# A change to a kernel

A Trainium2 kernel in raw Bass. Each change is traced through the code before it is run; then its result is given, and at the end why.

## The inputs

From the reference program:

~~~python
D_MODEL = 1024
BATCH = 1
SEQ = 1024
DEPTH = 2
GRID_W = 64
CTX_LEN = 256
HEAD_DIM = 64
ROPE_THETA = 10000.0
NORM_EPS = 1e-6
Q_BLOCK = 128
A_HEADS = 4
A_KV_HEADS = 2
B_HEADS = 4
B_QK_DIM = 32
B_V_DIM = 2 * B_QK_DIM
C_HEADS = 8
C_HEAD = 64
C_WIDTH = C_HEADS * C_HEAD
C_DECAY_LORA = 64
C_ICL_LORA = 64
C_GATE_LORA = 128
N_DIR = 2
C_GN_EPS = 64e-5
A_Q = A_HEADS * HEAD_DIM
A_KV = A_KV_HEADS * HEAD_DIM
B_Q = B_HEADS * 2 * B_QK_DIM
B_V = B_HEADS * B_V_DIM
C_SLICE = 3 * C_WIDTH + N_DIR * C_DECAY_LORA + N_DIR * C_ICL_LORA + C_GATE_LORA
IN_SPLITS = (A_Q, A_Q + A_KV, A_Q + 2 * A_KV, A_Q + 2 * A_KV + B_Q, A_Q + 2 * A_KV + 2 * B_Q, A_Q + 2 * A_KV + 2 * B_Q + B_V)
IN_WIDTH = A_Q + 2 * A_KV + 2 * B_Q + B_V + C_SLICE
MIX_WIDTH = A_HEADS * HEAD_DIM + B_HEADS * B_V_DIM + C_WIDTH
N_GROUPS = 4
EXPERTS_PER_GROUP = 8
N_EXPERTS = N_GROUPS * EXPERTS_PER_GROUP
TOP_K = 2
EXPERT_FF = 512
EXPERT_BLOCK = 128
~~~

The reference program's inputs, by name, type and shape:

~~~text
x: float32 [1, 1024, 1024]
c: float32 [1, 1024]
ctx: float32 [1, 256, 1024]
c_ctx: float32 [1024]
w_mod: float32 [2, 1024, 6144]
b_mod: float32 [2, 6144]
g_mix: float32 [2, 1024]
g_ffn: float32 [2, 1024]
w_in: float32 [2, 1024, 3200]
a_q_gain: float32 [2, 64]
a_k_gain: float32 [2, 64]
b_lq1: float32 [2, 32]
b_lk1: float32 [2, 32]
b_lq2: float32 [2, 32]
b_lk2: float32 [2, 32]
b_subln: float32 [2, 64]
c_mu: float32 [2, 1920]
c_w0: float32 [2, 2, 512]
c_w2: float32 [2, 2, 64, 512]
c_a0: float32 [2, 2, 512]
c_a2: float32 [2, 2, 64, 512]
c_g2: float32 [2, 128, 512]
c_k_k: float32 [2, 512]
c_k_a: float32 [2, 512]
c_r_k: float32 [2, 8, 64]
c_ln_w: float32 [2, 512]
c_ln_b: float32 [2, 512]
w_out: float32 [2, 1024, 1024]
r_w_group: float32 [2, 1024, 4]
r_b_group: float32 [2, 4]
r_w_expert: float32 [2, 1024, 32]
r_b_expert: float32 [2, 32]
e_w1: float32 [2, 32, 1024, 512]
e_w3: float32 [2, 32, 1024, 512]
e_w2: float32 [2, 32, 512, 1024]
g_final: float32 [1024]
~~~

## The kernel

This version passes the check below. Parts that the changes do not touch are left out, as marked.

~~~python
from contextlib import ExitStack, contextmanager
import numpy as np
import concourse.bass as bass
from concourse import mybir
F32 = mybir.dt.float32
I32 = mybir.dt.int32
U32 = mybir.dt.uint32
ALU = mybir.AluOpType
ACT = mybir.ActivationFunctionType
AX = mybir.AxisListType
ds = bass.ds
P = 128
D = 1024
DT = D // P
DEPTH = 2
SEQ = 1024
CTX = 256
TOK = SEQ + CTX
NT = TOK // P
CT = CTX // P
LT = SEQ // P
GRID_W = 64
EPS = 1e-6
HD = 64
A_Q, A_KV, B_Q, B_V = 256, 128, 256, 256
ATT = A_Q + 2 * A_KV + 2 * B_Q + B_V
CW = 512
CH = 8
# ... lines 29 to 32 left out
NG, EPG, NE, FF = 4, 8, 32, 512
# ... lines 34 to 36 left out
C = 64
NC_CTX = CTX // C
NC_LAT = SEQ // C
NZ = 2
ST = NZ * CH
PAD_ROWS = TOK + 3
SEGMENTS = {"ctx": (0, CT, 1), "lat": (CTX, LT, CTX + 2)}
def tokens_of(seg):
    return SEGMENTS[seg]
@contextmanager
def phase(nc):
    sems = []
    with ExitStack() as ctx:
        def sb(name, shape, dt=F32):
            return ctx.enter_context(nc.sbuf_tensor(nc_name(name), shape, dt))
        def sem(name):
            s = nc.alloc_semaphore(nc_name(name))
            sems.append(s)
            return s
# ... lines 56 to 62 left out
def rows(ap, start, n=P):
    return ap[ds(start, n), :]
# ... lines 65 to 76 left out
    cb, sb = table(32)
# ... lines 78 to 81 left out
    before = [i[:, None] < i[None, :], i[:, None] > i[None, :]]
# ... lines 83 to 109 left out
        self.gb = nc.dram_tensor("s_gb", [TOK, 2 * CW], F32).ap()
        self.yd = nc.dram_tensor("s_yd", [NZ, TOK, CW], F32).ap()
# ... lines 112 to 119 left out
        cond = sb("cond", [P, 2, DT])
# ... lines 121 to 132 left out
            def _(sp):
                sp.dma_start(cond[:, 0, :], ins["c"].rearrange("o (p t) -> p (o t)", t=DT)).then_inc(cond_in, 16)
                sp.dma_start(cond[:, 1, :], ins["c_ctx"].rearrange("(p t) -> p t", t=DT)).then_inc(cond_in, 16)
                sp.sem_inc(w_used, 2)
                for layer in range(DEPTH):
                    w = ins["w_mod"][layer].rearrange("(p t) n -> p t n", t=DT)
                    with sp.Fori(0, NCH // 2) as i:
                        for b in range(2):
                            n = (i * 2 + b)
                            sp.wait_ge(w_used, n + (1 + layer * NCH))
                            sp.dma_start(wt[b][:], w[:, :, ds(n * NW, NW)]).then_inc(w_in[b], 16)
                            src = ins["b_mod"][layer][ds(n * NW, NW)].partition_broadcast(2)
                            sp.dma_start(bias[b][:], src).then_inc(w_in[b], 16)
            @block.gpsimd
            def _(pool):
                pool.memset(zrow[:], 0.0).then_inc(zeroed, 1)
# ... lines 149 to 166 left out
            def _(dve):
                dve.wait_ge(sig_done, 1)
                dve.tensor_tensor(act[:].rearrange("p t j -> p j t"), cond[:], sig[:], ALU.mult).then_inc(act_done, 1)
                dve.sem_inc(stored, 32)
                for layer in range(DEPTH):
                    with dve.Fori(0, NCH // 2) as i:
                        for b in range(2):
                            n = (i * 2 + b)
                            dve.wait_ge(sums, n + (1 + layer * NCH))
                            dve.wait_ge(stored, (n + (1 + layer * NCH)) * 16)
                            dve.tensor_tensor(res[b][:], ps[0:2, b, :], bias[b][:], ALU.add).then_inc(added, 1)
            @block.tensor
            def _(pe):
                pe.wait_ge(act_done, 1)
                for layer in range(DEPTH):
                    with pe.Fori(0, NCH // 2) as i:
                        for b in range(2):
                            n = (i * 2 + b)
                            pe.wait_ge(w_in[b], (i + 1 + layer * NCH // 2) * 32)
                            if b == 0 and layer == 0:
                                pass
                            for t in range(DT):
                                mm = pe.matmul(ps[0:2, b, :], act[:, t, :], wt[b][:, t, :],
                                               start=(t == 0), stop=(t == DT - 1))
                            mm.then_inc(sums, 1)
                            pe.wait_ge(added, n + (1 + layer * NCH))
                            pe.sem_inc(w_used, 1)
NCK = [(n, min(512, IN_W - n)) for n in range(0, IN_W, 512)]
FIRST = {"ctx": 0, "lat": CT}
def input_projection_phase(nc, net, ps, layer):
    ins = net.ins
    with phase(nc) as (sb, sem):
        w = sb("w", [P, DT, IN_W])
        ident = sb("ident", [P, P])
        gain = sb("gain", [P, D])
        G = sb("G", [P, 2, D])
        S = sb("S", [P, 2, D])
# ... lines 204 to 206 left out
        small = sb("small", [P, 4])
        minus_half = sb("minus_half", [P, 1])
# ... lines 209 to 212 left out
        w_in, c_in, x_in, x_used = sem("w_in"), sem("c_in"), sem("x_in"), sem("x_used")
        mean_done, root_done, h_done = sem("mean_done"), sem("root_done"), sem("h_done")
        hT_ps, hT_done, prod, out_done, stored = (sem(n) for n in ("hT_ps", "hT_done", "prod", "out_done", "stored"))
        with nc.Block() as block:
            @block.sync
            def _(sp):
                sp.dma_start(ident[:], ins["k_ident"]).then_inc(c_in, 16)
                sp.dma_start(gain[:], ins["g_mix"][layer].partition_broadcast(P)).then_inc(c_in, 16)
                for j in range(2):
                    m = net.mod[layer][j]
                    sp.dma_start(S[:, j, :], m[0:D].partition_broadcast(P)).then_inc(c_in, 16)
                    sp.dma_start(G[:, j, :], m[D:2 * D].partition_broadcast(P)).then_inc(c_in, 16)
                sp.sem_inc(x_used, 1)
                for seg in ("ctx", "lat"):
                    r0, n, _ = tokens_of(seg)
                    with sp.Fori(0, n) as i:
                        sp.wait_ge(x_used, i + (1 + FIRST[seg]))
                        sp.dma_start(x[:], rows(net.x, i * P + r0)).then_inc(x_in, 16)
            @block.gpsimd
            def _(pool):
                pool.memset(minus_half[:], -0.5).then_inc(const_set, 1)
                pool.memset(zero[:], 0.0).then_inc(const_set, 1)
                pool.wait_ge(const_set, 2)
                if layer == 0:
                    pool.dma_start(net.ye[NE * P:].rearrange("(b p) n -> p b n", p=P),
                                   zero[:].unsqueeze(1).broadcast_to([P, OVER, D])).then_inc(ye_clear, 16)
                    pool.wait_ge(ye_clear, 16)
                for seg in ("ctx", "lat"):
                    with pool.Fori(0, tokens_of(seg)[1]) as i:
                        pool.wait_ge(mean_done, i + (1 + FIRST[seg]))
                        pool.tensor_tensor(small[:, 3:4], small[:, 1:2], minus_half[:], ALU.pow).then_inc(root_done, 1)
# ... lines 244 to 323 left out
def attention_phase(nc, net, ps, layer):
# ... lines 325 to 327 left out
    tiles_before = {"ctx": 0, "lat": CT if layer < DEPTH - 1 else 0}
    n_tiles = tiles_before["lat"] + LT
    chunks_before = {"ctx": 0, "lat": tiles_before["lat"] * HEADS}
    with phase(nc) as (sb, sem):
        ident = sb("ident", [P, P])
# ... lines 333 to 344 left out
        small = sb("small", [P, 4, 6])
# ... lines 346 to 358 left out
        c_in, v_in, lam_ready, lam_exp = sem("c_in"), sem("v_in"), sem("lam_ready"), sem("lam_exp")
        qk_in, qk_used, mean_done, root_done, qkr_done, qkr_ps, qkt_done = (
            sem(n) for n in ("qk_in", "qk_used", "mean_done", "root_done", "qkr_done", "qkr_ps", "qkt_done"))
        qs_clear, pool_step = sem("qs_clear"), sem("pool_step")
        qs_done, scores, max_done, exp_done, comb_done = (
            sem(n) for n in ("qs_done", "scores", "max_done", "exp_done", "comb_done"))
        chunk_ps, pT_done, pv_done, o_used = sem("chunk_ps"), sem("pT_done"), sem("pv_done"), sem("o_used")
        y_mean, y_root, y_done, stored = sem("y_mean"), sem("y_root"), sem("y_done"), sem("stored")
# ... lines 367 to 370 left out
        with nc.Block() as block:
# ... lines 372 to 589 left out
            def _(pe):
                pe.wait_ge(c_in, 16 * 15)
                pe.sem_inc(qkt_done, 2)
                for seg in ("ctx", "lat"):
                    with pe.Fori(0, tokens_of(seg)[1]) as i:
# ... lines 595 to 597 left out
                        for t in range(QB):
                            tr = pe.transpose(ps[:, t // 4, (t % 4) * P:(t % 4 + 1) * P],
# ... lines 600 to 608 left out
                for seg, kt in parts:
# ... lines 610 to 612 left out
                    with pe.Fori(0, tokens_of(seg)[1]) as i:
                        k = i + (1 + tiles_before[seg])
                        def turn_chunk(h, c):
# ... lines 616 to 618 left out
                            for t in range(n):
                                tr = pe.transpose(ps[:, 6, t * P:(t + 1) * P],
# ... lines 621 to 661 left out
def heads_of(ap, n=CH):
    return ap.rearrange("p (h d) -> p h d", d=HD)
def rwkv_input_phase(nc, net, ps, layer):
    ins = net.ins
    with phase(nc) as (sb, sem):
        ident = sb("ident", [P, P])
# ... lines 668 to 680 left out
        gb = sb("gb", [P, 2, CW])
        st = sb("st", [P, 5, CH])
        c_in, t_in, t_used, pf_done, lt_ps, lt_done = (sem(n) for n in
                                                       ("c_in", "t_in", "t_used", "pf_done", "lt_ps", "lt_done"))
        proj, pre_done, sig_done, ss_done, root_done, outs_done, stored = (
# ... lines 686 to 689 left out
        with nc.Block() as block:
# ... lines 691 to 711 left out
            def _(pool):
                pool.wait_ge(c_in, 160)
                for seg in ("ctx", "lat"):
                    with pool.Fori(0, tokens_of(seg)[1]) as i:
                        k = i + (1 + FIRST[seg])
                        pool.wait_ge(pf_done, k)
                        pool.tensor_tensor(kka[:], K, ka_g[:], ALU.mult).then_inc(pool_done, 1)
                        pool.tensor_tensor(rr[:], R, rk_g[:], ALU.mult).then_inc(pool_done, 1)
                        pool.wait_ge(kd_done, k)
                        pool.tensor_tensor(kd_sum[:], k_out[:, 0, :], k_out[:, 1, :], ALU.add).then_inc(pool_done, 1)
                        pool.wait_ge(pool_done, k * 4 - 1)
                        pool.tensor_tensor(rks[:], rr[:], kd_sum[:], ALU.mult).then_inc(pool_done, 1)
            @block.scalar
            def _(act):
                act.sem_inc(stored, 16 * 7)
                for seg in ("ctx", "lat"):
                    r0, n, _ = tokens_of(seg)
# ... lines 729 to 808 left out
            def _(pe):
                pe.wait_ge(c_in, 160)
                for seg in ("ctx", "lat"):
                    with pe.Fori(0, tokens_of(seg)[1]) as i:
                        k = i + (1 + FIRST[seg])
                        pe.wait_ge(pf_done, k)
                        for t in range(3):
                            tr = pe.transpose(ps[:, 0, t * P:(t + 1) * P],
# ... lines 817 to 825 left out
def scan_phase(nc, net, ps, layer):
    ins = net.ins
    PAIR = 2
    GR = PAIR * NZ
    TOP = LEVELS - 1
    with phase(nc) as (sb, sem):
        ident = sb("ident", [P, P])
# ... lines 833 to 843 left out
        G = sb("G", [P, PAIR, ST, P])
        at = sb("at", [P, 2, GR, CH, C])
        T, TT, YI = (sb(n, [P, GR, CH, C]) for n in ("T", "TT", "YI"))
        X = sb("X", [P, NZ, CH, C])
# ... lines 848 to 850 left out
        pe_step, pool_step = sem("pe_step"), sem("pool_step")
        in_sem = [sem("in_sem%d" % j) for j in range(PAIR)]
        stored = [sem("stored%d" % j) for j in range(PAIR)]
        c_in, ones_set, in_used, cums, ends, exps, end_exp, v_done, scaled = (
            sem(n) for n in ("c_in", "ones_set", "in_used", "cums", "ends", "exps", "end_exp", "v_done", "scaled"))
        turned, rac_done, kbc_done, g_ps, g_done, at_done, tt0_done = (
            sem(n) for n in ("turned", "rac_done", "kbc_done", "g_ps", "g_done", "at_done", "tt0_done"))
        t0_done, y_ps, yi_done, t_ps, t_done, tt_done, tt_ps, top_done = (
            sem(n) for n in ("t0_done", "y_ps", "yi_done", "t_ps", "t_done", "tt_done", "tt_ps", "top_done"))
        x_ps, x_done, u_ps, u_done, out_ps, out_done, s_ps, s_done = (
            sem(n) for n in ("x_ps", "x_done", "u_ps", "u_done", "out_ps", "out_done", "s_ps", "s_done"))
        segs = [("ctx", NC_CTX, 0, 0), ("lat", NC_LAT, CTX, NC_CTX)]
# ... lines 863 to 868 left out
        with nc.Block() as block:
# ... lines 870 to 887 left out
            def _(pool):
# ... lines 889 to 891 left out
                for seg, n, r0, before in segs:
                    with pool.Fori(0, n // PAIR) as i:
# ... lines 894 to 900 left out
                        for l in range(LEVELS):
                            for g in range(GR):
# ... lines 903 to 906 left out
                                elif l > 2:
                                    pool.wait_ge(y_ps, (k - 1) * (TOP * GR) + ((l - 3) * GR + g + 1))
# ... lines 909 to 912 left out
            def _(act):
                for j in range(PAIR):
                    act.sem_inc(stored[j], 32)
                for seg, n, r0, before in segs:
                    with act.Fori(0, n // PAIR) as i:
# ... lines 918 to 932 left out
                        for l in range(1, TOP):
                            for g in range(GR):
                                act.wait_ge(t_ps, (k - 1) * ((TOP - 1) * GR) + ((l - 1) * GR + g + 1))
                                act.activation(T[hi, g], bank(4 + g, hi), ACT.Copy).then_inc(t_done, 1)
                        for g in range(GR):
                            act.wait_ge(tt_ps, (k - 1) * GR + (g + 1))
                            act.activation(TT[hi, g], bank(4 + g, hi), ACT.Copy).then_inc(top_done, 1)
                        for j in range(PAIR):
                            for z in range(NZ):
                                act.wait_ge(x_ps, (k - 1) * 4 + (2 * j + z + 1))
                                act.activation(X[hi, z], bank(z, hi), ACT.Copy).then_inc(x_done, 1)
                            for z in range(NZ):
                                act.wait_ge(u_ps, (k - 1) * 4 + (2 * j + z + 1))
                                act.activation(vu[hi, j, zs(z), :], bank(2 + z, hi), ACT.Copy).then_inc(u_done, 1)
                            act.wait_ge(out_ps, k * PAIR + (j + 1))
                            act.wait_ge(stored[j], k * 32)
                            act.activation(yo[:, j].rearrange("p (z h) c -> p z (h c)", z=NZ), ps[0:C, 6:8, :],
                                           ACT.Copy).then_inc(out_done, 1)
# ... lines 951 to 958 left out
            def _(dve):
# ... lines 960 to 962 left out
                for seg, n, r0, before in segs:
                    with dve.Fori(0, n // PAIR) as i:
# ... lines 965 to 991 left out
                        for l in range(1, LEVELS):
                            for g in range(GR):
                                dve.wait_ge(y_ps, (k - 1) * (TOP * GR) + ((l - 1) * GR + g + 1))
# ... lines 995 to 1007 left out
            def _(pe):
# ... lines 1009 to 1011 left out
                for seg, n, r0, before in segs:
                    with pe.Fori(0, n // PAIR) as i:
# ... lines 1014 to 1030 left out
                        for j in range(PAIR):
                            for half, src in enumerate((rat, kbt)):
# ... lines 1033 to 1040 left out
                                for s in range(ST):
                                    tr = pe.transpose(ps[0:C, 4 * half + s // 4, (s % 4) * P:(s % 4 + 1) * P],
                                                      stc(src, j, s), ident[:])
                                tr.then_inc(turned, 1)
# ... lines 1045 to 1052 left out
                        for l in range(1, LEVELS):
                            for g in range(GR):
# ... lines 1055 to 1064 left out
                                mm.then_inc(y_ps, 1)
# ... lines 1066 to 1077 left out
                        for j in range(PAIR):
# ... lines 1079 to 1090 left out
                            for z in range(NZ):
                                pe.wait_ge(x_done, (k - 1) * 4 + (2 * j + z + 1))
                                pe.wait_ge(top_done, (k - 1) * GR + (NZ * j + z + 1))
                                pe.sem_inc(pe_step, 1)
                                for h in range(CH):
                                    mm = pe.matmul(bank(2 + z, hi)[:, h, :], TT[hi, NZ * j + z, h, :], X[hi, z, h, :],
                                                   start=True, stop=True)
                                mm.then_inc(u_ps, 1)
                            for z in range(NZ):
# ... lines 1100 to 1102 left out
                                for h in range(CH):
                                    s = CH * z + h
                                    mm = pe.matmul(bank(4 + z, slice(0, C))[:, h, :], stc(kbt, j, s), vu[:, j, s, :],
                                                   start=True, stop=True)
                                mm.then_inc(s_ps, 1)
                            pe.wait_ge(out_done, (k - 1) * PAIR + (j + 1))
                            pe.sem_inc(pe_step, 1)
                            for s in range(ST):
                                y = bank(6 + s // CH, slice(0, C))[:, s % CH, :]
                                pe.matmul(y, rac[:, j, s, 0:C], state[:, j, s // CH, s % CH, :], start=True, stop=False)
                                mm = pe.matmul(y, G[:, j, s, 0:C], vu[:, j, s, :], start=False, stop=True)
                            mm.then_inc(out_ps, 1)
# ... lines 1115 to 1122 stand in the diff
        ident = sb("ident", [P, P])
        w = sb("w", [P, DT, D])
        wr = sb("wr", [P, DT, RW])
        br = sb("br", [P, RW])
        rev = sb("rev", [P, RW])
        lnw, lnb = sb("lnw", [P, CW]), sb("lnb", [P, CW])
        gain = sb("gain", [P, D])
        GA, G, S = sb("GA", [P, 2, D]), sb("G", [P, 2, D]), sb("S", [P, 2, D])
        y = sb("y", [P, D])
        y2 = sb("y2", [P, CW])
        gb = sb("gb", [P, 2, CW])
# ... lines 1134 to 1153 stand in the diff
                bc = lambda ap: ap.partition_broadcast(P)
                sp.dma_start(ident[:], ins["k_ident"]).then_inc(c_in, 16)
                sp.dma_start(w[:], ins["w_out"][layer].rearrange("(t p) n -> p t n", p=P)).then_inc(c_in, 16)
                sp.dma_start(wr[:, :, 0:NG], ins["r_w_group"][layer].rearrange("(t p) n -> p t n", p=P)
                             ).then_inc(c_in, 16)
                sp.dma_start(wr[:, :, NG:], ins["r_w_expert"][layer].rearrange("(t p) n -> p t n", p=P)
                             ).then_inc(c_in, 16)
                sp.dma_start(br[:, 0:NG], bc(ins["r_b_group"][layer])).then_inc(c_in, 16)
                sp.dma_start(br[:, NG:], bc(ins["r_b_expert"][layer])).then_inc(c_in, 16)
                sp.dma_start(rev[:], bc(ins["k_rev"])).then_inc(c_in, 16)
                sp.dma_start(lnw[:], bc(ins["c_ln_w"][layer])).then_inc(c_in, 16)
                sp.dma_start(lnb[:], bc(ins["c_ln_b"][layer])).then_inc(c_in, 16)
                sp.dma_start(gain[:], bc(ins["g_ffn"][layer])).then_inc(c_in, 16)
                for j in range(2):
                    m = net.mod[layer][j]
# ... lines 1169 to 1211 stand in the diff
            def _(dve):
                dve.wait_ge(c_in, 16 * NCON)
# ... lines 1214 to 1228 stand in the diff
                        dve.drain()
                        dve.tensor_scalar(st[:, 1, :], st[:, 0, :], -1.0 / HD, None, ALU.mult)
                        dve.drain()
                        dve.tensor_tensor(heads_of(yc), heads_of(yc), b8(1), ALU.add)
                        dve.drain()
                        dve.tensor_tensor(ysq[:], yc, yc, ALU.mult)
                        dve.drain()
                        dve.tensor_reduce(st[:, 0, :], heads_of(ysq[:]), AX.X, ALU.add)
# ... lines 1237 to 1281 stand in the diff
                        def first_largest(v, r, top, out, at):
                            w_ = v.shape[-1]
                            dve.tensor_reduce(r1[:, top:top + 1], v, AX.X, ALU.max)
                            dve.drain()
                            c_ = sel[:, at, 0:w_]
                            dve.scalar_tensor_tensor(c_, v, r1[:, top:top + 1], r, ALU.is_equal, ALU.mult)
                            dve.drain()
                            dve.tensor_reduce(r1[:, top + 1:top + 2], c_, AX.X, ALU.max)
                            dve.drain()
                            dve.tensor_scalar(out, c_, r1[:, top + 1:top + 2], None, ALU.is_equal)
                            dve.drain()
                        pick = sel[:, 1, 0:NG]
                        first_largest(gl, rev[:, 0:NG], 0, pick, 0)
                        dve.tensor_scalar(ex[:, 0, 0:NG], gl, r1[:, 0:1], None, ALU.subtract)
                        dve.tensor_scalar(sel[:, 2, 0:NG], pick, 1.0, BIG, ALU.subtract, ALU.mult)
                        dve.drain()
                        dve.tensor_tensor(el3, el3, sel[:, 2, 0:NG].unsqueeze(2).broadcast_to([P, NG, EPG]), ALU.add)
# ... lines 1299 to 1350 stand in the diff
    n = NT - t0
    with phase(nc) as (sb, sem):
        ident, before, ones = sb("ident", [P, P]), sb("before", [P, P]), sb("ones", [P, P])
        before_e = sb("before_e", [NE, NE])
        e_row = sb("e_row", [P, NE])
        j_row = sb("j_row", [1, OVER])
        both = sb("both", [P, NT, NE])
        rank, place, w = sb("rank", [P, NT, NE]), sb("place", [P, NT, NE]), sb("w", [P, NT, NE])
        count, nov, shift = sb("count", [P, NE]), sb("nov", [P, NE]), sb("shift", [P, NE])
# ... lines 1360 to 1363 left out
        rowf = sb("rowf", [P, NT, 2])
        token = sb("token", [P, NT], I32)
        zero = sb("zero", [P, NB], I32)
        c_in, both_done, rank_ps, nov_done, novT_ps, novT_done, ov_ps, rows_done, cleared, scattered, pool_c = (
            sem(s) for s in ("c_in", "both_done", "rank_ps", "nov_done", "novT_ps", "novT_done", "ov_ps",
                             "rows_done", "cleared", "scattered", "pool_c"))
        with nc.Block() as block:
            @block.sync
            def _(sp):
                sp.dma_start(ident[:], ins["k_ident"]).then_inc(c_in, 16)
                sp.dma_start(before[:], ins["k_before"]).then_inc(c_in, 16)
                sp.dma_start(before_e[:], ins["k_before_e"]).then_inc(c_in, 16)
                sp.dma_start(e_row[:], ins["k_e_row"].partition_broadcast(P)).then_inc(c_in, 16)
                sp.dma_start(j_row[:], ins["k_j_row"].partition_broadcast(1)).then_inc(c_in, 16)
                sp.wait_ge(pool_c, 3)
                sp.dma_start(net.table.rearrange("(p b) o -> p (b o)", p=P), zero[:]).then_inc(cleared, 16)
            @block.gpsimd
            def _(pool):
                pool.memset(ones[:], 1.0).then_inc(pool_c, 1)
                pool.memset(zero[:], 0).then_inc(pool_c, 1)
                pool.iota(token[:], pattern=[[P, NT]], base=0, channel_multiplier=1).then_inc(pool_c, 1)
                pool.wait_ge(pool_c, 3)
                pool.wait_ge(cleared, 16)
                pool.wait_ge(rows_done, 1)
                for t in range(t0, NT):
                    for j in range(2):
                        pool.indirect_dma_start(net.table, bass.IndirectOffsetOnAxis(net.row[:, t, j:j + 1], 0),
                                                token[:, t:t + 1], None).then_inc(scattered, 16)
                pool.wait_ge(scattered, 16 * 2 * n)
# ... lines 1393 to 1440 left out
            def _(pe):
# ... lines 1442 to 1453 left out
                pe.transpose(ps[0:NE, 2, 0:P], nov[:], ident[:]).then_inc(novT_ps, 1)
                pe.wait_ge(novT_done, 1)
                pe.matmul(ps[:, 3, 0:NE], novT[:], before_e[:], start=True, stop=True).then_inc(ov_ps, 1)
def expert_phase(nc, net, ps, layer):
    ins = net.ins
    HF = FF // P
    with phase(nc) as (sb, sem):
        ident = sb("ident", [P, P])
# ... lines 1462 to 1465 left out
        xg = [sb(f"xg{b}", [P, D]) for b in range(2)]
# ... lines 1467 to 1471 left out
        c_in, pool_step, act_step = sem("c_in"), sem("pool_step"), sem("act_step")
# ... lines 1473 to 1475 left out
        x_in = [sem(f"x_in{b}") for b in range(2)]
        stored = [sem(f"stored{b}") for b in range(2)]
        x_ps, xT_done, up, sig, h_done, h_ps, hT_done, down, y_done = (
            sem(n) for n in ("x_ps", "xT_done", "up", "sig", "h_done", "h_ps", "hT_done", "down", "y_done"))
        UP = lambda b: 2 + 2 * b
        XB = lambda b: 6 * b
# ... lines 1482 to 1488 left out
        with nc.Block() as block:
            @block.sync
            def _(sp):
                sp.dma_start(ident[:], ins["k_ident"]).then_inc(c_in, 16)
# ... lines 1493 to 1511 left out
            def _(pool):
                pool.sem_inc(x_ps, 2)
                def pair(i, before):
                    m = i + (1 + before // 2)
                    for b in range(2):
                        q = i * 2 + (b + before + 1)
                        pool.wait_ge(x_ps, q)
                        pool.sem_inc(pool_step, 1)
# ... lines 1520 to 1522 left out
                        pool.sem_inc(pool_step, 1)
                        pool.indirect_dma_start(xg[b][:], None, net.f, bass.IndirectOffsetOnAxis(idx[b][:, 0:1], 0)
                                                ).then_inc(x_in[b], 16)
                pairs(pool, pair)
            @block.scalar
            def _(act):
                for b in range(2):
                    act.sem_inc(stored[b], 16)
                def pair(i, before):
                    m = i + (1 + before // 2)
                    for b in range(2):
                        q = i * 2 + (b + before + 1)
                        act.wait_ge(x_ps, q + 2)
                        act.activation(xT[b][:, 4:8, :], ps[:, XB(b) + 1, :].rearrange("p (t n) -> p t n", n=P),
                                       ACT.Copy).then_inc(xT_done, 1)
# ... lines 1538 to 1545 left out
                    for b in range(2):
# ... lines 1547 to 1549 left out
                        act.activation(yo[b][:], ps[:, UP(b):UP(b) + 2, :], ACT.Copy).then_inc(y_done, 1)
                        act.wait_ge(y_done, q + 2)
                        act.dma_start(rows(net.ye, (i * 2 + (b + before)) * P), yo[b][:]).then_inc(stored[b], 16)
# ... lines 1553 to 1560 left out
            def _(dve):
                def pair(i, before):
                    for b in range(2):
                        dve.wait_ge(x_ps, i * 2 + (b + before + 3))
                        dve.tensor_copy(xT[b][:, 0:4, :], ps[:, XB(b), :].rearrange("p (t n) -> p t n", n=P)
                                        ).then_inc(xT_done, 1)
                    for b in range(2):
                        dve.wait_ge(sig, i * 2 + (b + before + 1))
                        dve.tensor_tensor(sg[b][:], sg[b][:], ps[:, UP(b), :], ALU.mult)
                        dve.drain()
                        dve.tensor_tensor(h[b][:], sg[b][:], ps[:, UP(b) + 1, :], ALU.mult).then_inc(h_done, 1)
                pairs(dve, pair)
            @block.tensor
            def _(pe):
                pe.wait_ge(c_in, 16)
                pe.sem_inc(y_done, 2)
                def pair(i, before):
                    m = i + (1 + before // 2)
                    for b in range(2):
                        pe.wait_ge(x_in[b], m * 16)
                        for t in range(DT):
                            tr = pe.transpose(ps[:, XB(b) + t // 4, (t % 4) * P:(t % 4 + 1) * P],
# ... lines 1583 to 1594 left out
                    for b in range(2):
                        q = i * 2 + (b + before + 1)
                        pe.wait_ge(h_done, q)
                        for t in range(HF):
                            tr = pe.transpose(ps[:, 6 + b, t * P:(t + 1) * P], h[b][:, t:FF:HF], ident[:])
# ... lines 1600 to 1608 left out
def combine_phase(nc, net, ps, layer):
    ins = net.ins
    last = layer == DEPTH - 1
    segs = [("lat", 0)] if last else [("ctx", 0), ("lat", CT)]
    n_all = LT if last else NT
    with phase(nc) as (sb, sem):
        GA = sb("GA", [P, 2, D])
# ... lines 1616 to 1619 left out
        gate = sb("gate", [P, 2])
        small = sb("small", [P, 4])
        c_in, x_in, used, idx_done, y_in, mean_done, root_done, o_done, stored, pool_step = (
            sem(n) for n in ("c_in", "x_in", "used", "idx_done", "y_in", "mean_done", "root_done", "o_done",
                             "stored", "pool_step"))
        with nc.Block() as block:
            @block.sync
            def _(sp):
                for j in range(2):
                    sp.dma_start(GA[:, j, :], net.mod[layer][j][5 * D:6 * D].partition_broadcast(P)).then_inc(c_in, 16)
                sp.dma_start(gain[:], ins["g_final"].partition_broadcast(P)).then_inc(c_in, 16)
                sp.sem_inc(used, 1)
                for seg, before in segs:
                    r0, n, _ = tokens_of(seg)
                    with sp.Fori(0, n) as i:
                        sp.wait_ge(used, i + (1 + before))
                        sp.dma_start(x[:], rows(net.x, i * P + r0)).then_inc(x_in, 16)
            @block.gpsimd
            def _(pool):
                for seg, before in segs:
                    r0, n, _ = tokens_of(seg)
                    with pool.Fori(0, n) as i:
                        k = i + (1 + before)
                        pool.wait_ge(idx_done, k)
                        pool.sem_inc(pool_step, 1)
                        for j in range(2):
                            pool.indirect_dma_start(y[j][:], None, net.ye, bass.IndirectOffsetOnAxis(idx[j][:, 0:1], 0)
                                                    ).then_inc(y_in, 16)
            @block.scalar
            def _(act):
                act.sem_inc(stored, 16)
                for seg, before in segs:
                    r0, n, _ = tokens_of(seg)
                    with act.Fori(0, n) as i:
                        k = i + (1 + before)
                        if last:
                            act.wait_ge(mean_done, k)
                            act.activation(small[:, 2:3], small[:, 1:2], ACT.Sqrt).then_inc(root_done, 1)
                        act.wait_ge(o_done, k)
                        dst = rows(net.out[0], i * P) if last else rows(net.x, i * P + r0)
                        act.dma_start(dst, o[:]).then_inc(stored, 16)
                act.wait_ge(stored, 16 * (n_all + 1))
            @block.vector
            def _(dve):
                dve.wait_ge(c_in, 48)
                for seg, before in segs:
                    r0, n, _ = tokens_of(seg)
# ... lines 1667 to 1719 left out
def build(nc, ins, out):
    net = Net(nc, ins, out)
    with (nc.psum_tensor("ps", [P, 8, 512], F32) as ps_t, nc.sbuf_tensor("chosen", [P, NT, 2, NE], F32) as chosen,
          nc.sbuf_tensor("gate", [P, NT, 2], F32) as gate, nc.sbuf_tensor("row", [P, NT, 2], U32) as row,
          nc.sbuf_tensor("blocks", [1, OVER + 1], I32) as blocks):
        ps = ps_t[:]
        net.chosen, net.gate, net.row, net.blocks = chosen, gate, row, blocks
        steps = [lambda: modulation_phase(nc, net, ps)]
# ... lines 1728 to 1746 left out
~~~

## The check

Each version is built for the chip and then run in the instruction-level simulator with its race detector on. The run must end, and the outputs must be finite and agree with the reference within bounds. A version can fail by a data race, a semaphore race, a deadlock, NaN or inf, wrong values, a read of memory that it has not written, or a refusal by the build. The simulator fills memory that was never written with NaN and refuses most reads of bytes that still belong to an earlier tile. The race detector takes semaphore waits and drains, with what follows from them, as order. Queue order serves between TensorE's matmuls and transposes, except in the row-tile case below; on another engine it does not order a compute instruction's write after an earlier compute instruction's read, whatever the distance. It also counts as data races, when nothing orders them, two engines on one PSUM bank and 32-partition quadrant, reads included; two matmuls from different row tiles of one tiling mode into one bank and quadrant; and two Pool instructions in which different Q7 cores both read or both write the same 16 partitions, the cores being counted from each operand's start partition. A wait on an engine's compute instruction covers its earlier compute instructions. Most reads of SBUF or PSUM bytes last written under another tensor's name are refused, padding included.

## Change 1, to the kernel above

~~~diff
--- before.py
+++ after.py
@@ -1115,8 +1115,8 @@
 def mix_output_phase(nc, net, ps, layer):
     ins = net.ins
     last = layer == DEPTH - 1
-    segs = [("lat", 0)] if last else [("ctx", 0), ("lat", CT)]
-    n_all = LT if last else NT
+    T0 = CT if last else 0
+    n_all = NT - T0
     RW = NG + NE
     BIG = 1e30
     with phase(nc) as (sb, sem):
@@ -1134,20 +1134,32 @@
         ysq = sb("ysq", [P, CW])
         st = sb("st", [P, 6, CH])
         yT, fT = sb("yT", [P, DT, P]), sb("fT", [P, DT, P])
-        x, f, fs = sb("x", [P, D]), sb("f", [P, D]), sb("fs", [P, D])
+        x, f, fs, xg = sb("x", [P, D]), sb("f", [P, D]), sb("fs", [P, D]), sb("xg", [P, D])
         small = sb("small", [P, 4])
+        minus_half = sb("minus_half", [P, CH])
         lg = sb("lg", [P, RW])
         sel = sb("sel", [P, 4, RW])
         r1 = sb("r1", [P, 16])
         ex = sb("ex", [P, 2, NG + 1])
-        c_in, c_ready, y_in, y_used, x_in, x_used, x_stored = (
-            sem(n) for n in ("c_in", "c_ready", "y_in", "y_used", "x_in", "x_used", "x_stored"))
+        c_in, c_ready, y_in, y_free, x_in, x_used, x_stored = (
+            sem(n) for n in ("c_in", "c_ready", "y_in", "y_free", "x_in", "x_used", "x_stored"))
         var_done, root_done, y_done, y_ps, yT_done, prod = (
             sem(n) for n in ("var_done", "root_done", "y_done", "y_ps", "yT_done", "prod"))
         x_done, f_var, f_root, f_done, f_ps, fT_done, lg_ps, f_stored = (
             sem(n) for n in ("x_done", "f_var", "f_root", "f_done", "f_ps", "fT_done", "lg_ps", "f_stored"))
-        diff_done, exp_done = sem("diff_done"), sem("exp_done")
+        diff_done, exp_done, y_mid, y_aff, prod_used, lg_used, pool_step, half_set = (
+            sem(n) for n in ("diff_done", "exp_done", "y_mid", "y_aff", "prod_used", "lg_used", "pool_step", "half_set"))
         NCON = 16
+        def steps(eng, step):
+            lo = max(T0, CT - 1) + 2 + (1 if T0 == 0 else 0)
+            for i in range(T0 - 1, lo):
+                step(i, lambda d, i=i: T0 <= i + d < NT)
+            with eng.Fori(lo, NT - 1) as i:
+                step(i, lambda d: True)
+            for i in range(NT - 1, NT + 3):
+                step(i, lambda d, i=i: T0 <= i + d < NT)
+        def cond(i, d):
+            return 1 if isinstance(i, int) and i + d < CT else 0
         with nc.Block() as block:
             @block.sync
             def _(sp):
@@ -1169,43 +1181,65 @@
                     sp.dma_start(GA[:, j, :], bc(m[2 * D:3 * D])).then_inc(c_in, 16)
                     sp.dma_start(S[:, j, :], bc(m[3 * D:4 * D])).then_inc(c_in, 16)
                     sp.dma_start(G[:, j, :], bc(m[4 * D:5 * D])).then_inc(c_in, 16)
-                sp.sem_inc(y_used, 1)
+                sp.sem_inc(y_free, 1)
                 sp.sem_inc(x_stored, 16)
-                for seg, before in segs:
-                    r0, n, _ = tokens_of(seg)
-                    with sp.Fori(0, n) as i:
-                        k = i + (1 + before)
-                        r = i * P + r0
-                        sp.wait_ge(y_used, k)
-                        sp.dma_start(y[:, 0:CW], rows(net.y, r)[:, 0:CW]).then_inc(y_in, 16)
-                        sp.dma_start(y[:, CW:D], rows(net.yd[0], r)).then_inc(y_in, 16)
-                        sp.dma_start(y2[:], rows(net.yd[1], r)).then_inc(y_in, 16)
-                        sp.dma_start(gb[:].rearrange("p j c -> p (j c)"), rows(net.gb, r)).then_inc(y_in, 16)
-                        sp.wait_ge(x_stored, k * 16)
-                        sp.wait_ge(x_used, k)
-                        sp.dma_start(x[:], rows(net.x, r)).then_inc(x_in, 16)
+                with sp.Fori(T0, NT) as t:
+                    k = t + (1 - T0)
+                    r = t * P
+                    sp.wait_ge(y_free, k)
+                    sp.dma_start(y[:, 0:CW], rows(net.y, r)[:, 0:CW]).then_inc(y_in, 16)
+                    sp.dma_start(y[:, CW:D], rows(net.yd[0], r)).then_inc(y_in, 16)
+                    sp.dma_start(y2[:], rows(net.yd[1], r)).then_inc(y_in, 16)
+                    sp.dma_start(gb[:].rearrange("p j c -> p (j c)"), rows(net.gb, r)).then_inc(y_in, 16)
+                    sp.wait_ge(x_stored, k * 16)
+                    sp.wait_ge(x_used, k)
+                    sp.dma_start(x[:], rows(net.x, r)).then_inc(x_in, 16)
+            @block.gpsimd
+            def _(pool):
+                pool.memset(minus_half[:], -0.5).then_inc(half_set, 1)
+                pool.wait_ge(half_set, 1)
+                pool.wait_ge(c_in, 16 * NCON)
+                def step(i, tile):
+                    k = i + (1 - T0)
+                    if tile(-1):
+                        pool.wait_ge(f_var, k - 1)
+                        pool.sem_inc(pool_step, 1)
+                        pool.tensor_tensor(small[:, 2:3], small[:, 1:2], minus_half[:, 0:1], ALU.pow).then_inc(f_root, 1)
+                    if tile(1):
+                        pool.wait_ge(var_done, k + 1)
+                        pool.sem_inc(pool_step, 1)
+                        pool.tensor_tensor(st[:, 3, :], st[:, 2, :], minus_half[:], ALU.pow).then_inc(root_done, 1)
+                        yc = y[:, CW:D]
+                        pool.wait_ge(y_mid, k + 1)
+                        pool.tensor_tensor(yc, yc, lnw[:], ALU.mult).then_inc(y_aff, 1)
+                        pool.wait_ge(y_aff, k * 3 + 1)
+                        pool.tensor_tensor(yc, yc, lnb[:], ALU.add).then_inc(y_aff, 1)
+                        pool.wait_ge(y_aff, k * 3 + 2)
+                        pool.tensor_tensor(yc, yc, gb[:, 1, :], ALU.add).then_inc(y_aff, 1)
+                        pool.wait_ge(y_aff, k * 3 + 3)
+                        pool.tensor_tensor(yc, yc, gb[:, 0, :], ALU.mult).then_inc(y_done, 1)
+                steps(pool, step)
             @block.scalar
             def _(act):
                 act.sem_inc(f_stored, 16)
-                for seg, before in segs:
-                    r0, n, _ = tokens_of(seg)
-                    with act.Fori(0, n) as i:
-                        k = i + (1 + before)
-                        act.wait_ge(var_done, k)
-                        act.activation(st[:, 3, :], st[:, 2, :], ACT.Sqrt).then_inc(root_done, 1)
-                        act.wait_ge(y_ps, k * 2)
-                        act.activation(yT[:, 4:8, :], ps[:, 1, :].rearrange("p (t n) -> p t n", n=P),
-                                       ACT.Copy).then_inc(yT_done, 1)
-                        act.wait_ge(x_done, k)
-                        act.dma_start(rows(net.x, i * P + r0), x[:]).then_inc(x_stored, 16)
-                        act.wait_ge(f_var, k)
-                        act.activation(small[:, 2:3], small[:, 1:2], ACT.Sqrt).then_inc(f_root, 1)
-                        act.wait_ge(f_ps, k * 2)
-                        act.activation(fT[:, 4:8, :], ps[:, 5, :].rearrange("p (t n) -> p t n", n=P),
-                                       ACT.Copy).then_inc(fT_done, 1)
-                        act.dma_start(rows(net.f, i * P + r0), f[:]).then_inc(f_stored, 16)
-                        act.wait_ge(diff_done, k)
+                def step(i, tile):
+                    k = i + (1 - T0)
+                    if tile(-1):
+                        act.wait_ge(x_done, k - 1)
+                        act.dma_start(rows(net.x, (i - 1) * P), x[:]).then_inc(x_stored, 16)
+                        act.wait_ge(f_ps, k - 1)
+                        act.activation(fT[:], ps[:, 4:6, :].rearrange("p b (t n) -> p (b t) n", n=P), ACT.Copy
+                                       ).then_inc(fT_done, 1)
+                        act.dma_start(rows(net.f, (i - 1) * P), f[:]).then_inc(f_stored, 16)
+                    if tile(1):
+                        act.wait_ge(y_ps, k + 1)
+                        act.activation(yT[:], ps[:, 0:2, :].rearrange("p b (t n) -> p (b t) n", n=P), ACT.Copy
+                                       ).then_inc(yT_done, 1)
+                        act.sem_inc(y_free, 1)
+                    if tile(-2):
+                        act.wait_ge(diff_done, k - 2)
                         act.activation(ex[:, 1, :], ex[:, 0, :], ACT.Exp).then_inc(exp_done, 1)
+                steps(act, step)
                 act.wait_ge(f_stored, 16 * (n_all + 1))
                 act.wait_ge(x_stored, 16 * (n_all + 1))
             @block.vector
@@ -1214,15 +1248,25 @@
                 for j in range(2):
                     dve.scalar_tensor_tensor(G[:, j, :], G[:, j, :], 1.0, gain[:], ALU.add, ALU.mult)
                 dve.sem_inc(x_used, 1)
-                for seg, before in segs:
-                    r0, n, _ = tokens_of(seg)
-                    j = 1 if seg == "ctx" else 0
-                    with dve.Fori(0, n) as i:
-                        k = i + (1 + before)
-                        tile = i + r0 // P
-                        yc = y[:, CW:D]
-                        b8 = lambda q: st[:, q, :].unsqueeze(2).broadcast_to([P, CH, HD])
-                        dve.wait_ge(y_in, k * 64)
+                b8 = lambda q: st[:, q, :].unsqueeze(2).broadcast_to([P, CH, HD])
+                yc = y[:, CW:D]
+                def step(i, tile):
+                    k = i + (1 - T0)
+                    j = cond(i, -1)
+                    if tile(-1):
+                        dve.wait_ge(prod, k - 1)
+                        dve.tensor_tensor(xg[:], ps[:, 2:4, :], GA[:, j, :].rearrange("p (a n) -> p a n", a=2), ALU.mult
+                                          ).then_inc(prod_used, 1)
+                        dve.drain()
+                        dve.wait_ge(x_in, (k - 1) * 16)
+                        dve.tensor_tensor(x[:], x[:], xg[:], ALU.add).then_inc(x_done, 1)
+                        dve.drain()
+                        dve.scalar_tensor_tensor(fs[:], x[:], 1.0, x[:], ALU.mult, ALU.mult, accum_out=small[:, 0:1])
+                        dve.drain()
+                        dve.tensor_scalar(small[:, 1:2], small[:, 0:1], 1.0 / D, EPS, ALU.mult, ALU.add
+                                          ).then_inc(f_var, 1)
+                    if tile(1):
+                        dve.wait_ge(y_in, (k + 1) * 64)
                         dve.tensor_tensor(yc, yc, y2[:], ALU.add)
                         dve.drain()
                         dve.tensor_reduce(st[:, 0, :], heads_of(yc), AX.X, ALU.add)
@@ -1237,45 +1281,33 @@
                         dve.drain()
                         dve.tensor_scalar(st[:, 2, :], st[:, 0, :], 1.0 / HD, GN_EPS, ALU.mult, ALU.add
                                           ).then_inc(var_done, 1)
-                        dve.wait_ge(root_done, k)
-                        dve.reciprocal(st[:, 4, :], st[:, 3, :])
-                        dve.drain()
-                        dve.tensor_tensor(heads_of(yc), heads_of(yc), b8(4), ALU.mult)
-                        dve.drain()
-                        dve.tensor_tensor(yc, yc, lnw[:], ALU.mult)
-                        dve.drain()
-                        dve.tensor_tensor(yc, yc, lnb[:], ALU.add)
-                        dve.drain()
-                        dve.tensor_tensor(yc, yc, gb[:, 1, :], ALU.add)
-                        dve.drain()
-                        dve.tensor_tensor(yc, yc, gb[:, 0, :], ALU.mult).then_inc(y_done, 1)
-                        dve.wait_ge(y_ps, k * 2)
-                        dve.tensor_copy(yT[:, 0:4, :], ps[:, 0, :].rearrange("p (t n) -> p t n", n=P)
-                                        ).then_inc(yT_done, 1)
-                        dve.sem_inc(y_used, 1)
-                        dve.wait_ge(prod, k)
-                        dve.tensor_tensor(fs[:], ps[:, 2:4, :], GA[:, j, :].rearrange("p (a n) -> p a n", a=2), ALU.mult)
-                        dve.drain()
-                        dve.wait_ge(x_in, k * 16)
-                        dve.tensor_tensor(x[:], x[:], fs[:], ALU.add).then_inc(x_done, 1)
-                        dve.drain()
-                        dve.scalar_tensor_tensor(fs[:], x[:], 1.0, x[:], ALU.mult, ALU.mult, accum_out=small[:, 0:1])
-                        dve.drain()
-                        dve.tensor_scalar(small[:, 1:2], small[:, 0:1], 1.0 / D, EPS, ALU.mult, ALU.add
-                                          ).then_inc(f_var, 1)
-                        dve.wait_ge(f_root, k)
-                        dve.reciprocal(small[:, 3:4], small[:, 2:3])
-                        dve.drain()
-                        dve.scalar_tensor_tensor(fs[:], x[:], small[:, 3:4], G[:, j, :], ALU.mult, ALU.mult)
-                        dve.drain()
-                        dve.wait_ge(f_stored, k * 16)
+                    if tile(-1):
+                        dve.wait_ge(f_root, k - 1)
+                        dve.scalar_tensor_tensor(fs[:], x[:], small[:, 2:3], G[:, j, :], ALU.mult, ALU.mult)
+                        dve.drain()
+                        dve.sem_inc(x_used, 1)
+                        dve.wait_ge(f_stored, (k - 1) * 16)
+                        if tile(-2):
+                            dve.wait_ge(f_ps, k - 2)
                         dve.tensor_tensor(f[:], fs[:], S[:, j, :], ALU.add).then_inc(f_done, 1)
-                        dve.sem_inc(x_used, 1)
-                        dve.wait_ge(f_ps, k * 2 - 1)
-                        dve.tensor_copy(fT[:, 0:4, :], ps[:, 4, :].rearrange("p (t n) -> p t n", n=P)
-                                        ).then_inc(fT_done, 1)
-                        dve.wait_ge(lg_ps, k)
-                        dve.tensor_tensor(lg[:], ps[:, 6, 0:RW], br[:], ALU.add)
+                    if tile(1):
+                        dve.wait_ge(root_done, k + 1)
+                        dve.tensor_tensor(heads_of(yc), heads_of(yc), b8(3), ALU.mult).then_inc(y_mid, 1)
+                    if tile(-3):
+                        dve.wait_ge(exp_done, k - 3)
+                        dve.tensor_reduce(r1[:, 8:9], ex[:, 1, 0:NG], AX.X, ALU.add)
+                        dve.tensor_scalar(r1[:, 9:10], ex[:, 1, NG:NG + 1], 1.0, None, ALU.add)
+                        dve.drain()
+                        dve.tensor_tensor(r1[:, 10:11], r1[:, 8:9], r1[:, 9:10], ALU.mult)
+                        dve.drain()
+                        dve.reciprocal(r1[:, 11:12], r1[:, 10:11])
+                        dve.drain()
+                        dve.tensor_tensor(r1[:, 12:13], r1[:, 11:12], ex[:, 1, NG:NG + 1], ALU.mult)
+                        dve.drain()
+                        dve.tensor_copy(net.gate[:, ds(i - 3, 1), :], r1[:, 11:13].unsqueeze(1))
+                    if tile(-2):
+                        dve.wait_ge(lg_ps, k - 2)
+                        dve.tensor_tensor(lg[:], ps[:, 6, 0:RW], br[:], ALU.add).then_inc(lg_used, 1)
                         dve.drain()
                         gl, el = lg[:, 0:NG], lg[:, NG:]
                         el3 = el.rearrange("p (g e) -> p g e", g=NG)
@@ -1299,52 +1331,49 @@
                         dve.drain()
                         one, two = sel[:, 1, 0:NE], sel[:, 3, 0:NE]
                         first_largest(el, rev[:, NG:], 2, one, 0)
-                        dve.tensor_copy(net.chosen[:, ds(tile, 1), 0, :], one.unsqueeze(1))
+                        dve.tensor_copy(net.chosen[:, ds(i - 2, 1), 0, :], one.unsqueeze(1))
                         dve.scalar_tensor_tensor(el, one, -2.0 * BIG, el, ALU.mult, ALU.add)
                         dve.drain()
                         first_largest(el, rev[:, NG:], 4, two, 0)
-                        dve.tensor_copy(net.chosen[:, ds(tile, 1), 1, :], two.unsqueeze(1))
+                        dve.tensor_copy(net.chosen[:, ds(i - 2, 1), 1, :], two.unsqueeze(1))
                         dve.tensor_tensor(ex[:, 0, NG:NG + 1], r1[:, 4:5], r1[:, 2:3], ALU.subtract
                                           ).then_inc(diff_done, 1)
-                        dve.wait_ge(exp_done, k)
-                        dve.tensor_reduce(r1[:, 8:9], ex[:, 1, 0:NG], AX.X, ALU.add)
-                        dve.tensor_scalar(r1[:, 9:10], ex[:, 1, NG:NG + 1], 1.0, None, ALU.add)
-                        dve.drain()
-                        dve.tensor_tensor(r1[:, 10:11], r1[:, 8:9], r1[:, 9:10], ALU.mult)
-                        dve.drain()
-                        dve.reciprocal(r1[:, 11:12], r1[:, 10:11])
-                        dve.drain()
-                        dve.tensor_tensor(r1[:, 12:13], r1[:, 11:12], ex[:, 1, NG:NG + 1], ALU.mult)
-                        dve.drain()
-                        dve.tensor_copy(net.gate[:, ds(tile, 1), :], r1[:, 11:13].unsqueeze(1))
-                        dve.drain()
+                steps(dve, step)
+                dve.drain()
             @block.tensor
             def _(pe):
                 pe.wait_ge(c_in, 16 * NCON)
-                for seg, before in segs:
-                    with pe.Fori(0, tokens_of(seg)[1]) as i:
-                        k = i + (1 + before)
-                        pe.wait_ge(y_done, k)
-                        for t in range(DT):
-                            tr = pe.transpose(ps[:, t // 4, (t % 4) * P:(t % 4 + 1) * P], y[:, t * P:(t + 1) * P], ident[:])
-                            if t % 4 == 3:
-                                tr.then_inc(y_ps, 1)
-                        pe.wait_ge(yT_done, k * 2)
+                def step(i, tile):
+                    k = i + (1 - T0)
+                    if tile(0):
+                        pe.wait_ge(yT_done, k)
+                        if tile(-1):
+                            pe.wait_ge(prod_used, k - 1)
                         for c in range(2):
                             for t in range(DT):
                                 mm = pe.matmul(ps[:, 2 + c, :], yT[:, t, :], w[:, t, c * 512:(c + 1) * 512],
                                                start=(t == 0), stop=(t == DT - 1))
                         mm.then_inc(prod, 1)
-                        pe.wait_ge(f_done, k)
+                    if tile(-1):
+                        pe.wait_ge(f_done, k - 1)
                         for t in range(DT):
                             tr = pe.transpose(ps[:, 4 + t // 4, (t % 4) * P:(t % 4 + 1) * P],
                                               f[:, t * P:(t + 1) * P], ident[:])
-                            if t % 4 == 3:
-                                tr.then_inc(f_ps, 1)
-                        pe.wait_ge(fT_done, k * 2)
+                        tr.then_inc(f_ps, 1)
+                    if tile(1):
+                        pe.wait_ge(y_done, k + 1)
+                        for t in range(DT):
+                            tr = pe.transpose(ps[:, t // 4, (t % 4) * P:(t % 4 + 1) * P], y[:, t * P:(t + 1) * P],
+                                              ident[:])
+                        tr.then_inc(y_ps, 1)
+                    if tile(-1):
+                        pe.wait_ge(fT_done, k - 1)
+                        if tile(-2):
+                            pe.wait_ge(lg_used, k - 2)
                         for t in range(DT):
                             mm = pe.matmul(ps[:, 6, 0:RW], fT[:, t, :], wr[:, t, :], start=(t == 0), stop=(t == DT - 1))
                         mm.then_inc(lg_ps, 1)
+                steps(pe, step)
 def placement_phase(nc, net, ps, layer):
     ins = net.ins
     t0 = CT if layer == DEPTH - 1 else 0
~~~

### Trace

1. Hunks in order.
 - Header: `segs` gives way to `T0`, `n_all = NT - T0`.
 - Allocations: new `xg` [P, 1024] and `minus_half` [P, 8]. Semaphores `y_free`, `y_mid`, `y_aff`, `prod_used`, `lg_used`, `pool_step` and `half_set` appear, and `y_used` goes. Helpers `steps` and `cond` are new.
 - sync: one `Fori(T0, NT)` loading y, y2, gb, then x.
 - gpsimd: new block with two `pow` ops and the affine tail on `yc`.
 - scalar: the Sqrt ops go; it copies banks 0-1 into `yT` and 4-5 into `fT`, stores x and f, and computes Exp.
 - vector: order is tile i-1 (x), tile i+1 (statistics), tile i-1 (f), tile i+1 (scale), tile i-3 (gate), tile i-2 (routing).
 - tensor: product i, f transposes i-1, y transposes i+1, logits i-1.

2. Trips of `steps`. NT = 1280/128 = 10, CT = 2. In layer 0, T0 = 0 and lo = max(0, 1) + 2 + 1 = 4: static i = -1..3, loop 4..8, static 9..12. In the last layer, T0 = 2 and lo = 4: static 1..3, loop 4..8, static 9..12. The loop passes `lambda d: True`, so every tile from i-3 to i+1 must be in range. Layer 0 at i=4 has i-3 = 1, in range. The last layer at i=4 has i-3 = 1, below T0 = 2. Step 8 follows this.

3. `cond`: j = `cond(i, -1)` is 1 when i-1 < 2 for a static i. In the loop i-1 >= 3, so 0 is right.

4. Space and legality. The phase has w 32 KiB, wr 1152 bytes, GA/G/S 24 KiB, yT/fT 8 KiB, and some 40 KiB more; 4 KiB for `xg` is far from the limit. Pool operands are all SBUF: `small`, `st`, `minus_half`, `y`, `lnw`, `lnb`, `gb`. The Trainium skill's PSUM page bars GpSimd from PSUM, and no operand here is there. `minus_half` is set, and `half_set` is waited on before use.

5. PSUM hand-offs in layer 0.
 - Banks 0-1: transposes of i+1 follow `pe.wait_ge(yT_done, k)` in the same step, so ACT has finished the read of tile i.
 - Banks 2-3: `pe.wait_ge(prod_used, k - 1)` covers the read into `xg`.
 - Banks 4-5: `fT_done` of tile i-2 was waited on a step earlier.
 - Bank 6: `lg_used` k-2 closes it.
 - Is `yT` overwritten while the product reads it? ACT waits `y_ps` k+1, whose transposes stand after the product on the tensor queue; matmuls complete in program order by the Trainium skill's TensorE page. Closed.

6. SBUF hand-offs. `st[:, 3]` is rewritten by Pool after `var_done` of the next tile, which DVE raises after its earlier read. `small[:, 2:3]` has the same shape through `f_var`. `y_aff` thresholds for tile i+1 are 3k+1, 3k+2 and 3k+3 on a base of 3k: consistent. `f` is rewritten after its store (`f_stored`) and its transpose (`f_ps` k-2). `ex[:, 0]` is rewritten after `exp_done` k-3. `y`, `y2` and `gb` are reloaded after `y_free`, which ACT raises after waiting for `y_ps`; that chain includes the Pool and DVE reads. No race here.

7. Does the order of waits close a cycle? The sync queue, for each t, runs: wait `y_free` k, four loads adding 64 to `y_in`, wait `x_stored` k*16, wait `x_used` k, load x. The loads of y for t+1 thus stand behind the wait on `x_used` for t. In DVE, `x_used` rises by 1 before the steps, then once per tile by `dve.sem_inc(x_used, 1)` in the second `tile(-1)` block, after `dve.wait_ge(y_in, (k + 1) * 64)`. By hand for layer 0:
 - sync t=0, k=1: `y_free` 1, y(0) loads, `y_in` reaches 64; `x_stored` 16 and `x_used` 1 are met, x(0) loads, `x_in` 16.
 - DVE i=-1, k=0: `tile(1)` is tile 0 and waits for 64, met. Pool finishes y(0), PE transposes it, ACT copies `yT` and raises `y_free` to 2.
 - sync t=1, k=2: y(1) loads, `y_in` reaches 128. Then it needs `x_stored` >= 32 and `x_used` >= 2.
 - DVE i=0, k=1: `tile(-1)` is false, and `tile(1)` waits for 128, met. Tile 1 proceeds; `x_used` stays 1.
 - PE i=0 makes product 0, and `prod` becomes 1.
 - DVE i=1, k=2: `tile(-1)` is tile 0; `prod` >= 1 and `x_in` >= 16 are met, `x_done` and `f_var` rise. ACT stores x(0), bringing `x_stored` to 32. DVE then waits `y_in` >= 192, the loads of tile 2.
 - sync is still in t=1 at `x_used` >= 2; the y(2) loads come in t=2. The increment that would make `x_used` 2 is in DVE step 1 behind the wait for 192.
 Can anything else raise `x_used`? The mix phase's printed lines hold only the initial increment and this one. Could y(2) be issued elsewhere? Only the sync loop loads y. Sync waits on DVE and DVE on sync, whatever the timing.

8. The place left from step 2: last layer, DVE i=4, k=3. `dve.wait_ge(exp_done, k - 3)` is a wait for 0, and the reduce reads `ex[:, 1, 0:NG]`. The first Exp of that phase is for tile 2, and ACT waits on `diff_done` 1, raised later in the same DVE step. The phase allocates its own `ex`, so this reads bytes nothing in it has written. It is a real second fault, but in layer 1.

9. Old waits that went: the wait on DVE before the x load remains in `x_used`, after a drain as before. The removed final `dve.drain()` per tile is replaced by one after `steps`, and gate writes otherwise have drains before any rewrite of r1.

10. Weighing. The unwritten read in step 8 is certain if DVE reaches i=4 in layer 1. The cycle in step 7 comes in layer 0 at the third tile and depends on no schedule, so it is met first. The forecast is a hang: DVE held at `y_in` 192 and sync held at `x_used` 2.

Verdict before the run: it deadlocks (chance of passing: 2 in 100).

### Result

The version deadlocked.

~~~text
DeadlockException: Deadlock detected!
simulate(): machine quiescent with 42 timeline(s) still parked — deadlock:
  core 0 I-6465: parked on SemWait { wait: SyncWait { sync_type: semaphore, id: 105, ant_name: Some("x_used_2"), wait_mode: sem_ge_reg, wait_value: None, wait_reg: Some("SP_tmp_6440") }, receive_overhead_ns: 0 }
  core 0 I-6499: parked on SemWait { wait: SyncWait { sync_type: semaphore, id: 107, ant_name: Some("var_done_1"), wait_mode: sem_ge_imm, wait_value: Some(3), wait_reg: None }, receive_overhead_ns: 8 }
  core 0 I-6588: parked on SemWait { wait: SyncWait { sync_type: semaphore, id: 117, ant_name: Some("f_ps_1"), wait_mode: sem_ge_imm, wait_value: Some(1), wait_reg: None }, receive_overhead_ns: 8 }
  core 0 I-6706: parked on SemWait { wait: SyncWait { sync_type: semaphore, id: 102, ant_name: Some("y_in_1"), wait_mode: sem_ge_imm, wait_value: Some(192), wait_reg: None }, receive_overhead_ns: 7 }
  core 0 I-7238: parked on SemWait { wait: SyncWait { sync_type: semaphore, id: 116, ant_name: Some("f_done_1"), wait_mode: sem_ge_imm, wait_value: Some(1), wait_reg: None }, receive_overhead_ns: 29 }
[cut]
~~~

## Trying a fix

Step 7 found the deadlock: the message has DVE parked on `y_in` 192 and sync on `x_used`, its count in a register; the cut hides the rest. Tile t+1's y loads must precede tile t's x load. Step 8's early loop entry is mended as well, through `lo`.

~~~diff
--- before.py
+++ after.py
@@ -1152,5 +1152,5 @@
         NCON = 16
         def steps(eng, step):
-            lo = max(T0, CT - 1) + 2 + (1 if T0 == 0 else 0)
+            lo = max(T0, CT - 1) + 3
             for i in range(T0 - 1, lo):
                 step(i, lambda d, i=i: T0 <= i + d < NT)
@@ -1184,5 +1184,5 @@
                 sp.sem_inc(y_free, 1)
                 sp.sem_inc(x_stored, 16)
-                with sp.Fori(T0, NT) as t:
+                def load_y(t):
                     k = t + (1 - T0)
                     r = t * P
@@ -1192,7 +1192,15 @@
                     sp.dma_start(y2[:], rows(net.yd[1], r)).then_inc(y_in, 16)
                     sp.dma_start(gb[:].rearrange("p j c -> p (j c)"), rows(net.gb, r)).then_inc(y_in, 16)
+                def load_x(t):
+                    k = t + (1 - T0)
+                    r = t * P
                     sp.wait_ge(x_stored, k * 16)
                     sp.wait_ge(x_used, k)
                     sp.dma_start(x[:], rows(net.x, r)).then_inc(x_in, 16)
+                load_y(T0)
+                with sp.Fori(T0, NT - 1) as t:
+                    load_y(t + 1)
+                    load_x(t)
+                load_x(NT - 1)
             @block.gpsimd
             def _(pool):
~~~

`load_y(t + 1)` needs only `y_free` from tile t, raised in step t-1; `load_x(t)` then waits for step t, whose y is already on its way. Thresholds are unchanged, and each tile loads once. `lo` becomes 4 and 5, so the last layer's loop first reads `ex` for tile 2. The remaining risk is a race that the hang hid; the hand-offs, walked again, show none, so a pass is likely. Chance of passing: 86 in 100.

The patched version passed the check.

The run confirms that both layers' mix phases finish and the outputs agree; the patched version was not run on a chip. The patch cures the deadlock and keeps the pipeline. It gives up issuing tile t's x load ahead of y(t+1). The `lo` hunk was not run alone. "needs only `y_free`" is too narrow: in the queue, `load_y(t + 1)` also stands behind `load_x(t - 1)`.

## Why change 1 failed

The rule is in the code: a queue runs its waits in order, so an increment that stands behind a wait cannot help to meet it. In the previous kernel DVE raised `x_used` for a tile before waiting for the next tile's y, which kept sync's order of loads safe. A chip would hang too (not run); the Trainium skill's page on debugging hangs names unsatisfiable semaphore waits as a cause.

The trace in hindsight. The forecast was right. Step 7 decided it, and its order of events holds.

The second fault, in step 8, was never reached, so no run shows it. By the code it is real: the loop's trips all pass `lambda d: True`, so the first trip must have i-3 at or above T0.

To carry over. When a consumer is software-pipelined so that it waits for a later tile's load before freeing an earlier tile's buffer, check that the loading queue does not issue that load behind the wait for that same release of the buffer. A wait for the buffer's release by a still earlier tile may stand in front of it, as `load_x(t - 1)` does in the patched version.
